# A change to a kernel

A Trainium2 kernel in raw Bass. Each change is traced through the code before it is run; then its result is given, and at the end why.

## The inputs

From the reference program:

~~~python
D_MODEL = 1024
BATCH = 1
SEQ = 1024
DEPTH = 2
DEC_BATCH = 8
DEC_SEQ = 8
PAST_LEN = 8192
PAGE_SIZE = 128
N_EVEN = (DEPTH + 1) // 2
N_ODD = DEPTH // 2
HG_HEADS = 4
HG_KDIM = 128
HG_VDIM = D_MODEL // 2 // HG_HEADS
HG_QDIM = HG_HEADS * HG_KDIM
HG_WIDTH = HG_HEADS * HG_VDIM
MLA_HEADS = 4
QK_NOPE = 128
QK_ROPE = 64
V_HEAD = 128
Q_LORA = 384
KV_LORA = 256
LAT_DIM = KV_LORA + QK_ROPE
MLA_WIDTH = MLA_HEADS * V_HEAD
MLA_SCALE = (QK_NOPE + QK_ROPE) ** -0.5
ROPE_THETA = 10000.0
Q_BLOCK = 128
NEG_BIG = -1e30
TINY = 1e-30
GLA_HEADS = 4
GLA_KEY = D_MODEL // 2
GLA_VAL = D_MODEL
GLA_HK = GLA_KEY // GLA_HEADS
GLA_HV = GLA_VAL // GLA_HEADS
GATE_RANK = 16
GATE_TAU = 16.0
D_FF = 4 * D_MODEL
CHUNK = 64
EPS = 1e-6
EVEN_SPLIT = [HG_QDIM, HG_QDIM, HG_WIDTH, HG_WIDTH, Q_LORA, KV_LORA, QK_ROPE]
EVEN_COLS = sum(EVEN_SPLIT)
ODD_SPLIT = [GLA_KEY, GLA_KEY, GLA_VAL, GLA_VAL, GATE_RANK]
ODD_COLS = sum(ODD_SPLIT)
kernel_name = 'hybrid_hgrn2_mla_gla_decode_step'
~~~

The reference program's inputs, by name, type and shape:

~~~text
x_prompt: float32 [1, 1024, 1024]
x_sample: float32 [8, 8, 1024]
cache_mla: float32 [1, 640, 128, 320]
state_hgrn: float32 [1, 8, 4, 128, 128]
state_gla: float32 [1, 8, 4, 128, 256]
page_table: int32 [8, 64]
norm_mix: float32 [2, 1024]
norm_mlp: float32 [2, 1024]
norm_final: float32 [1024]
w_in_even: float32 [1, 1024, 2752]
lower_bounds: float32 [1, 512]
hgrn_norm: float32 [1, 128]
q_norm: float32 [1, 384]
w_uq: float32 [1, 384, 768]
kv_norm: float32 [1, 256]
w_uk: float32 [1, 4, 256, 128]
w_uv: float32 [1, 4, 256, 128]
w_out_even: float32 [1, 1024, 1024]
w_in_odd: float32 [1, 1024, 3088]
w_alpha2: float32 [1, 16, 512]
b_alpha: float32 [1, 512]
gla_norm: float32 [1, 256]
w_out_odd: float32 [1, 1024, 1024]
w_up: float32 [2, 1024, 4096]
w_down: float32 [2, 4096, 1024]
~~~

## The kernel

This version passes the check below. Parts that the changes do not touch are left out, as marked.

~~~python
import math
from contextlib import ExitStack
import numpy as np
import concourse.bass as bass
from concourse import mybir
F32 = mybir.dt.float32
F32R = mybir.dt.float32r
I32 = mybir.dt.int32
ACT = mybir.ActivationFunctionType
ALU = mybir.AluOpType
AX = mybir.AxisListType
P = 128
D = 1024
KD = D // P
SEQ = 1024
NB, TS = 8, 8
NS = NB * TS
T = SEQ + NS
HEADS = 4
# ... lines 20 to 24 left out
Q_LORA, KV_LORA, ROPE = 384, 256, 64
# ... lines 26 to 28 left out
ROPE_THETA = 10000.0
NEG = -1e30
EPS = 1e-6
# ... lines 32 to 37 stand in the diff
PRODUCTS = (1, 2, 6, 5, 7, 3, 4)
class Kit:
    pass
class Stage:
    def __init__(self, nc, name):
        self.nc, self.name, self.stack, self.sems = nc, name, ExitStack(), []
    def __enter__(self):
        return self
    def __exit__(self, *a):
        self.stack.__exit__(*a)
        self.nc.clear_and_free_semaphores(self.sems)
        self.nc.all_engine_barrier()
    def sb(self, name, shape, dt=F32):
        return self.stack.enter_context(self.nc.sbuf_tensor(f"{self.name}_{name}", shape, dt))
# ... lines 52 to 55 left out
    def ps(self, name, shape, dt=F32):
        return self.stack.enter_context(self.nc.psum_tensor(f"{self.name}_{name}", shape, dt))
    def sem(self, name):
        self.sems.append(self.nc.alloc_semaphore(f"{self.name}_{name}"))
        return self.sems[-1]
# ... lines 61 to 68 left out
def mm3(pe, out, w_hi, w_lo, x_hi, x_lo, first, last, onto=False):
# ... lines 70 to 72 left out
def keep_running(pe, K, bank, count):
    for _ in range(count):
        pe.matmul(bank[:, 0:P], K.ident[:], K.ident[:], start=True, stop=True)
# ... lines 76 to 78 left out
def load_stage(nc, K, following, second):
    with Stage(nc, "load") as s:
        filled = s.sem("filled")
        K.const_in, K.first_in, K.second_in = (s.carried(n) for n in ("const_in", "first_in", "second_in"))
        K.x_in = [s.carried(f"x_in{k}") for k in range(KD)]
        block = s.block()
# ... lines 85 to 87 left out
        def _(sp):
            load_following(sp, K, following, K.first_in)
            fetch(sp, 1)
            sp.dma_start(K.acc[:, 0:KD * P].rearrange("p (k n) -> p k n", n=P), second).then_inc(K.second_in, 16)
# ... lines 92 to 104 left out
def store_stage(nc, K):
    with Stage(nc, "store") as s:
# ... lines 107 to 113 left out
        block = s.block()
# ... lines 115 to 151 left out
        def _(sp):
            sp.dma_start(weight[:], K.norm_final.rearrange("(a d) -> a d", a=1).broadcast_to([P, D])).then_inc(weight_in, 16)
# ... lines 154 to 162 left out
    def __init__(self, s, K, sq, own=None):
        self.K, self.sq, self.own = K, sq, own
# ... lines 165 to 185 left out
        for c, (t0, tn) in enumerate(self.SUMS):
# ... lines 187 to 195 left out
        self.K, self.sq = K, sq
# ... lines 197 to 214 left out
class FirstWeights:
# ... lines 216 to 218 left out
    def half(self, i):
        return [v[:, i * 512:(i + 1) * 512] for v in self.views]
# ... lines 221 to 235 left out
    for c, (t0, tn) in chunks:
# ... lines 237 to 241 left out
    for c, (t0, tn) in chunks:
        pe.matmul(bank[c][:, 0:tn], w_lo[:, k, :], x_hi[:, k, t0:t0 + tn], start=False, stop=False)
    pe.wait_ge(xlo_done, k + 1)
    for c, (t0, tn) in chunks:
# ... lines 246 to 269 left out
def mlp_stage(nc, K, name, norm, w_up, w_down, following):
    PAIRS, HALF = FF // (2 * P), T // 2
    C = HALF // 2
    N = len(PRODUCTS)
    at = {p: n for n, p in enumerate(PRODUCTS)}
    BLOCKS, GROUPS = PAIRS // 2, KD // 2
# ... lines 276 to 285 left out
    STEPS = STEPS_UP + len(DOWN)
# ... lines 287 to 293 left out
    with Stage(nc, name) as s:
# ... lines 295 to 303 left out
        X = [s.ps(f"X{i}", [P, 2, 512]) for i in range(2)]
        Y, Z = s.ps("Y", [P, 2, 512]), s.ps("Z", [P, 2, 512])
# ... lines 306 to 318 left out
        block = s.block()
# ... lines 320 to 392 left out
        FIRST_FORMS = {1: (0, 0), 2: (1, 0), 3: (1, 1), B12: (0, 1)}
# ... lines 394 to 461 left out
        def _(act):
# ... lines 463 to 470 left out
            def w_high(i):
                src, sums_needed = source(i)
# ... lines 473 to 485 left out
                act.activation(slot(i)[0], src, ACT.Copy).then_inc(whi_done, 1)
            def x_high(p):
                n = place[p]
                for kt in range(4):
                    if p in FIRST_FORMS:
                        odd, half = FIRST_FORMS[p]
                        k = 2 * kt + odd
                        act.activation(f_hi[:, n, kt, :], x_part(k, half), ACT.Copy, scale=w_norm(k)).then_inc(xhi_done, 1)
# ... lines 494 to 653 left out
        def _(dve):
# ... lines 655 to 658 left out
            def x_low(p):
                n = place[p]
                for kt in range(4):
                    dve.wait_ge(xhi_done, 4 * HIGHS.index(p) + kt + 1)
                    if p in FIRST_FORMS:
                        odd, half = FIRST_FORMS[p]
# ... lines 665 to 670 left out
            def plain_out(m, n):
                part = PARTS[n]
                bank, b, half = {"11": (X[0], b11, 0), "21": (Y, b21, 0), "12": (Z, b12, 1), "22": (X[1], b22, 1)}[part]
# ... lines 674 to 690 left out
            def c_relu(m, p):
                b, half, n = {2: (b11, 0, 0), 7: (b22, 1, 1), 3: (b12, 1, 2)}[p]
# ... lines 693 to 723 left out
            def down_add(v, p):
                i = step_down[v, p]
                g = v % GROUPS
                bank, k, half = {1: (X[v % 2], 0, 0), 2: (Y, 0, 0), 6: (X[v % 2], 0, 1), 5: (Z, 1, 1), 7: (X[v % 2], 1, 1),
# ... lines 728 to 818 left out
        def _(pe):
# ... lines 820 to 893 left out
            for v, p in DOWN:
# ... lines 895 to 897 left out
                of, q = {1: (v - 2, 4), 2: (v - 1, 2), 6: (v, 1), 5: (v - 1, 3), 7: (v, 6), 3: (v, 5), 4: (v, 7)}[p]
                if of >= 0:
                    pe.wait_ge(added, step_down[of, q] - STEPS_UP + 1)
                else:
                    pe.wait_ge(read, 4 * (PAIRS + of) + {4: 4, 2: 1, 3: 3}[q])
# ... lines 903 to 913 left out
def even_stage(nc, K, M):
    GROUPS = [("q", i) for i in range(HEADS)] + [("cq", i) for i in range(3)] + [("ckv", i) for i in range(2)] + [("kr", 0)]
# ... lines 916 to 925 left out
    with Stage(nc, "even") as s:
# ... lines 927 to 929 left out
        bank = [[s.ps(f"bank{i}{c}", [P, 512]) for c in range(NC)] for i in range(2)]
# ... lines 931 to 947 left out
        first = FirstWeights(s, K.first, *(v[:, 0].rearrange("p k n -> p (k n)") for v in (w_hi, w_lo)), hi_done, lo_done)
        s.take_over([K.const_in, K.first_in, K.second_in, *K.x_in])
        second = K.acc[:, 0:KD * P].rearrange("p (k n) -> p k n", n=P)
        block = s.block()
# ... lines 952 to 956 left out
        def _(sp):
# ... lines 958 to 970 left out
            for g in range(2, N + 2):
# ... lines 972 to 974 left out
                if g == 4:
                    for dst, src in ((M.cos, K.c_cos), (M.sin, K.c_sin), (M.rot, K.c_rot), (M.diag, K.c_causal)):
                        sp.dma_start(dst[:], src).then_inc(const_in, 16)
# ... lines 978 to 985 left out
        def _(act):
            def split(g):
                i = g % 2
                act.activation(w_hi[:, i, :, :], second if g == 1 else raw[i], ACT.Copy).then_inc(hi_done, 1)
# ... lines 990 to 1041 left out
        def _(dve):
            first.low(dve, 0)
            for k in range(KD):
# ... lines 1045 to 1048 left out
                if k == 3:
                    dve.wait_ge(hi_done, 2)
                    dve.tensor_tensor(w_lo[:, 1, :, :], second, r32(w_hi[:, 1, :, :]), ALU.subtract).then_inc(lo_done, 1)
# ... lines 1052 to 1136 left out
def latent_stage(nc, K, M):
# ... lines 1138 to 1157 left out
    with Stage(nc, "latent") as s:
# ... lines 1159 to 1171 left out
        block = s.block()
# ... lines 1173 to 1175 left out
        def wait_filled(eng, name):
            eng.wait_ge(filled, at[name] + 1)
        def wait_read(eng, name):
            eng.wait_ge(read_dve if USES[at[name]][1] == "D" else read_act, read_at[name])
        def pairs(ap):
# ... lines 1181 to 1190 left out
        def _(pool):
            for k in range(3):
                pool.wait_ge(whi_done, 2 * k + 2)
                pool.tensor_tensor(w_lo[:, k, 0:4, :], M.w_uq[:, k, :, 0:P], r32(w_hi[:, k, 0:4, :]), ALU.subtract)
                pool.tensor_tensor(pairs(w_lo[:, k:k + 1, 4:6, :]), M.w_uq[:, k:k + 1, :, P:192],
                                   pairs(r32(w_hi[:, k:k + 1, 4:6, :])), ALU.subtract).then_inc(wlo_done, 1)
        @block.tensor
        def _(pe):
# ... lines 1199 to 1208 left out
            def queries(g):
# ... lines 1210 to 1360 left out
def ask_for_rows(pool, K, M, slot, step, j, done):
    of = bass.IndirectOffsetOnAxis(ap=M.index[:, 4 * step + j:4 * step + j + 1], axis=0)
# ... lines 1363 to 1375 left out
def prompt_attention_stage(nc, K, M):
# ... lines 1377 to 1384 left out
    with Stage(nc, "pattn") as s:
# ... lines 1386 to 1390 left out
        S = [s.ps(f"S{i}", [P, SEQ]) for i in range(2)]
        PT = s.ps("PT", [P, 8, P])
        O = [s.ps(f"O{i}", [P, 512]) for i in range(2)]
# ... lines 1394 to 1398 left out
        M.levels = K.first[:].bitcast(I32).rearrange("p (l t) -> p l t", l=len(LEVELS) + 1)
# ... lines 1400 to 1406 left out
        block = s.block()
        @block.sync
        def _(sp):
            sp.dma_start(pages[:], K.page_table.broadcast_to([P, NB * PAGES])).then_inc(table_in, 16)
            sp.dma_start(unit[:], K.c_unit).then_inc(table_in, 16)
# ... lines 1412 to 1417 left out
            sp.dma_start(M.levels, K.c_levels).then_inc(ends, 16)
# ... lines 1419 to 1423 left out
        def _(pool):
            parts = M.index.shape[1] * P // pages.shape[1] // 8
            pool.wait_ge(table_in, 32)
            for n in range(parts):
                of = slice(32 * n, 32 * n + 32)
# ... lines 1429 to 1513 left out
        def _(pe):
            def score(n):
# ... lines 1516 to 1525 left out
                for c, (k0, kn) in enumerate(chunks):
                    side = own if not wide(n) else c
                    of = slice(ROPE * side, ROPE * side + ROPE)
# ... lines 1529 to 1564 left out
def even_mix_stage(nc, K, M, following):
    Q = HEADS * TS
    GR, BL = 4, 4
    STEPS = NB * PAGES // (GR * BL)
    PER = STEPS // NB
    GROUPS = STEPS * GR
# ... lines 1571 to 1581 left out
    C = SEQ // P
    L, LS, UC = len(LEVELS) + 1, 4, 4
# ... lines 1584 to 1623 left out
    with Stage(nc, "mix") as s:
# ... lines 1625 to 1642 left out
        state, s0 = s.sb("state", [P, C, P]), s.sb("s0", [P, NB, P])
        v_own = s.sb("v_own", [NS, NB, P])
        pages = nc.alloc_sbuf_tensor_at("mix_pages", [P, NB * P], I32, offset=nc.sbuf_base - 4 * NB * P)[NS:NS + 1, 0:NB * PAGES]
        levels, starts, own = M.levels, K.acc, s.sb("own", [NS, NB])
# ... lines 1647 to 1650 left out
        S, O, HB = s.ps("S", [P, 2, 512]), s.ps("O", [P, 512]), s.ps("HB", [P, C, P])
        S_both = S[:, :, 0:256]
        pair = [O[0:NS, 256:256 + NS], O[0:NS, 256 + NS:256 + 2 * NS]]
# ... lines 1654 to 1667 left out
        cleared, following_in = s.sem("cleared"), s.sem("following_in")
# ... lines 1669 to 1672 left out
        q_dec_made, k_dec_made, diffed, decayed, x_made, paired, a_out = (s.sem(n) for n in (
# ... lines 1674 to 1678 left out
        block = s.block()
        def row(base, h):
            return slice(base + h * P, base + (h + 1) * P)
        def half(ap, m, second):
            n = ap.shape[-1]
            return ap.rearrange("p (n m) -> p n m", m=2 * m)[:, :, m:2 * m] if second else \
                ap.rearrange("p (n m) -> p n m", m=2 * m)[:, :, 0:m]
# ... lines 1686 to 1709 left out
        def _(sp):
# ... lines 1711 to 1713 left out
            def store_s0(h):
                sp.wait_ge(us_out, 2 * h + 2)
                sp.dma_start(K.hgrn_sample[:, h, :, :].rearrange("b k v -> k b v"), s0[:]).then_inc(s0_stored, 16)
# ... lines 1717 to 1719 left out
            def next_state(h):
                sp.wait_ge(s0_stored, 16 * h)
                sp.dma_start(s0[:], K.state_hgrn[0][:, h, :, :].rearrange("b k v -> k b v")).then_inc(s0_in, 16)
# ... lines 1723 to 1733 left out
            def next_query(h):
                sp.wait_ge(x_made, 7 * h + 7)
                sp.wait_ge(paired, L * h + 1)
# ... lines 1737 to 1774 left out
            sp.wait_ge(a_out, L * HEADS)
            load_following(sp, K, following, following_in)
            sp.wait_ge(x_made, 7 * HEADS)
            sp.wait_ge(paired, L * HEADS)
# ... lines 1779 to 1793 left out
        def _(pool):
# ... lines 1795 to 1819 left out
            def own_values(h):
# ... lines 1821 to 1823 left out
                pool.tensor_tensor(v_own[:], v_tok[0:NS, C:C + 1, :].broadcast_to([NS, NB, P]),
                                   own[:].unsqueeze(2).broadcast_to([NS, NB, P]), ALU.mult).then_inc(own_made, 1)
# ... lines 1826 to 1842 left out
            pool.memset(a[:], 0.0).then_inc(cleared, 1)
# ... lines 1844 to 1854 left out
        def _(pe):
# ... lines 1856 to 1910 left out
            def value(step):
# ... lines 1912 to 1916 left out
                for h in range(HEADS):
                    if 2 * (step + 1) == SLOTS * h + 16 - LEAD:
                        pe.wait_ge(h_o_out, h + 1)
                    if h and 2 * (step + 1) == SLOTS * h + 4 - LEAD:
                        pe.wait_ge(a_out, L * h + 1)
# ... lines 1922 to 1935 left out
            def level(h, li):
                if li == 0:
                    if h:
                        pe.wait_ge(k_ready, h)
                        pe.wait_ge(q_ready, h)
                        pe.wait_ge(h_o_out, h)
                    first, second = hk, hq
                else:
                    pe.wait_ge(x_made, 7 * h + li)
                    pe.wait_ge(a_out, L * h + li)
                    first = second = x[(li - 1) % 2]
                for c in range(C):
                    t = slice(c * P, (c + 1) * P)
                    end = pe.matmul(HB[:, c, :], first[:, t], second[:, t], start=True, stop=True)
                if li < LS:
                    before = SLOTS * h - LEAD - 1 + (6 + li if li else first_level_at(h))
                    if before // 2:
                        pe.wait_ge(gathered, before // 2)
                    end = pe.matmul(pair[li % 2], first[:, SEQ:T], second[:, SEQ:T], start=True, stop=True)
                end.then_inc(paired, 1)
# ... lines 1956 to 1963 left out
            def head_values(h):
                pe.wait_ge(a_out, L * h + L)
# ... lines 1966 to 2041 left out
        def _(act):
# ... lines 2043 to 2065 left out
            def sigmoids(h):
                if h:
                    act.wait_ge(f_in, 16 * h)
                if h:
                    act.wait_ge(x_made, 7 * h)
                    act.wait_ge(k_dec_made, h)
                    act.wait_ge(paired, L * (h - 1) + 1)
# ... lines 2073 to 2079 left out
            def gate_sigmoid(h):
                act.wait_ge(gate_in, 16 * h + 16)
                act.wait_ge(paired, L * h + L)
# ... lines 2083 to 2094 left out
            def decays(h, n):
# ... lines 2096 to 2098 left out
                act.activation(half(d, LEVELS[n], True), half(d, LEVELS[n], True), ACT.Exp).then_inc(decayed, 1)
# ... lines 2100 to 2117 left out
            def head_out(h):
                act.wait_ge(a_out, L * h + L)
# ... lines 2120 to 2201 left out
        def _(dve):
# ... lines 2203 to 2268 left out
            def scale(h, n):
# ... lines 2270 to 2275 left out
                if n >= 2:
                    dve.wait_ge(paired, L * h + n)
                dve.tensor_tensor(half(x[z][:, 0:w], d, False), half(dec[:, z, 0:w], d, False),
                                  half(hk[:, 0:w], d, False), ALU.mult)
                dve.tensor_tensor(half(x[z][:, 0:w], d, True), half(dec[:, z, 0:w], d, True),
                                  half(hq[:, 0:w], d, True), ALU.mult).then_inc(x_made, 1)
            def keep(h, li):
                dve.wait_ge(paired, L * h + li + 1)
                if li == 0:
                    if h:
                        dve.wait_ge(h_valued, 2 * h)
                    for g in range(2):
                        dve.copy_predicated(a[:, 4 * g:4 * g + 4, :], levels[:, 0:1, :].broadcast_to([P, 4, P]),
                                            HB[:, 4 * g:4 * g + 4, :])
                    return
                d = LEVELS[li - 1]
                n = P // (2 * d)
                dve.wait_ge(a_out, L * h + li)
                end = dve.copy_predicated(
                    a[:, 0:C, :].rearrange("p c (n m) -> p c n m", m=2 * d)[:, :, :, d:2 * d],
                    half(levels[:, li, :], d, True).unsqueeze(1).broadcast_to([P, C, n, d]),
                    HB[:].rearrange("p c (n m) -> p c n m", m=2 * d)[:, :, :, d:2 * d])
                if li >= LS:
                    end.then_inc(a_out, 1)
            def keep_pair(h, li):
                if li == 0:
                    dve.copy_predicated(a[0:NS, C, 0:NS], levels[0:NS, 0, 0:NS], pair[0]).then_inc(a_out, 1)
                    return
                d = LEVELS[li - 1]
                dve.copy_predicated(half(a[0:NS, C, 0:NS], d, True), half(levels[0:NS, li, 0:NS], d, True),
                                    half(pair[li % 2], d, True)).then_inc(a_out, 1)
# ... lines 2307 to 2407 left out
            dve.wait_ge(cleared, 1)
# ... lines 2409 to 2431 left out
def odd_stage(nc, K, G, following):
    GROUPS = [("R", 0), ("R", 1), ("A", 0), ("R", 2), ("R", 3), ("R", 4)]
# ... lines 2434 to 2445 left out
    LS = 4
# ... lines 2447 to 2465 left out
    with Stage(nc, "odd") as s:
# ... lines 2467 to 2469 left out
        bank = [[s.ps(f"bank{i}{c}", [P, 512]) for c in range(NC)] for i in range(2)]
# ... lines 2471 to 2484 left out
        G.z_stored = [16 * len([g for g in range(N) if g != GATE and place(g) % ZB == i]) for i in range(ZB)]
        G.v_stored = [(z_out[place(at["V", i]) % ZB], 16 * (place(at["V", i]) // ZB + 1)) for i in range(2)]
# ... lines 2487 to 2489 left out
        diffed, decayed, form_made, last_made, scan_in = (s.sem(n) for n in (
            "diffed", "decayed", "form_made", "last_made", "scan_in"))
        form_out = [s.sem(f"form_out{i}") for i in range(DB)]
        following_in, cleared = s.sem("following_in"), s.sem("cleared")
        first = FirstWeights(s, K.first, *(v[:, 0].rearrange("p k n -> p (k n)") for v in (w_hi, w_lo)), hi_done, lo_done)
        block = s.block()
        wv = K.w_in_odd[0].rearrange("(k p) n -> p k n", p=P)
        def half(ap, m, second):
            return ap.rearrange("p (n m) -> p n m", m=2 * m)[:, :, m:2 * m] if second else \
                ap.rearrange("p (n m) -> p n m", m=2 * m)[:, :, 0:m]
# ... lines 2500 to 2508 left out
        def _(sp):
# ... lines 2510 to 2523 left out
            def load_scan():
# ... lines 2525 to 2528 left out
                    sp.wait_ge(z_out[n % ZB], 16 * (n // ZB + 1))
                for n in range(G.FB):
# ... lines 2531 to 2537 stand in the diff
            sp.wait_ge(cleared, 2)
            for j in range(QUARTERS):
                sp.dma_start(w2[j * GATE_COLS:j * GATE_COLS + GATE_RANK, :], K.w_alpha2[0]).then_inc(gate_in, 16)
            with nc.allow_non_contiguous_dma(reason="a column of b_alpha for each head, once"):
# ... lines 2542 to 2558 left out
            sp.wait_ge(scan_in, 16 * (G.FB + 3))
            sp.wait_ge(following_in, 16)
        @block.scalar
        def _(act):
# ... lines 2563 to 2576 left out
            def decay(h, n):
# ... lines 2578 to 2587 left out
                act.activation(half(d, LEVELS[n], True), half(d, LEVELS[n], True), ACT.Exp).then_inc(decayed, 1)
# ... lines 2589 to 2617 left out
        def _(dve):
# ... lines 2619 to 2630 left out
            def evacuate(g, c):
# ... lines 2632 to 2641 left out
                src = bank[g % 2][c]
# ... lines 2643 to 2659 left out
            def scale(h, n):
# ... lines 2661 to 2667 left out
                if n == Q_DEC:
                    C = SEQ // P
# ... lines 2670 to 2676 left out
                dve.tensor_tensor(half(d, m, True), half(d, m, True), half(q[:, 0:w], m, True), ALU.mult).then_inc(form_made, 1)
# ... lines 2678 to 2685 left out
        def _(pool):
            def split(g):
                i = g % 2
                if g == GATE:
                    pool.wait_ge(raw_in[i], 16 * (g // 2 + i))
                    pool.tensor_tensor(w_gate[:, :, 0:GATE_RANK], raw[i][:, :, 0:GATE_RANK],
                                       K.norms[:, 2, :].unsqueeze(2).broadcast_to([P, KD, GATE_RANK]), ALU.mult).then_inc(lo_done, 1)
# ... lines 2693 to 2712 left out
            pool.memset(w2[:], 0.0).then_inc(cleared, 1)
            pool.memset(w_gate[:, :, GATE_RANK:GATE_COLS], 0.0).then_inc(cleared, 1)
# ... lines 2715 to 2721 left out
        def _(pe):
# ... lines 2723 to 2734 left out
            def gate():
                rows = KD // QUARTERS
                pe.wait_ge(cleared, 2)
# ... lines 2738 to 2765 left out
            keep_running(pe, K, logits[0], 5)
def gla_stage(nc, K, G):
    VC = 2
    V = VC * P
    C = SEQ // P
    L, LS = len(LEVELS) + 1, 4
    ITEMS, FB, RB = L + 1, G.FB, 5
    QW = 32
# ... lines 2774 to 2779 stand in the diff
        return 4 if p < HEADS else 0
    def update_slot(p):
        return 5 if p < HEADS else 1
# ... lines 2783 to 2788 left out
    def banks_in_order():
        uses = []
        for p in range(HEADS + 1):
            for i in range(SLOTS):
# ... lines 2793 to 2796 left out
                if p and i == sample_slot(p):
                    uses.append((("os", p - 1, 0), "A"))
# ... lines 2799 to 2809 left out
    at = {name: n for n, (name, _) in enumerate(USES)}
# ... lines 2811 to 2815 left out
    with Stage(nc, "gla") as s:
        f = G.f
        v, early_gate = s.sb("v", [P, VC, T]), s.sb("gate", [P, VC, T])
        k_dec, q_dec = s.sb("k_dec", [P, T]), s.sb("q_dec", [P, T + QW - TS])
# ... lines 2820 to 2835 stand in the diff
            "paired", "a_out", "s_made", "o_read", "o_summed", "own_made", "us_made"))
        rstd_out, gate_made, normed, final = (s.sem(n) for n in ("rstd_out", "gate_made", "normed", "final"))
        state_stored = s.sem("state_stored")
        s0_stored, last_gate_in = [s.sem(f"s0_stored{i}") for i in range(2)], s.sem("last_gate_in")
        s.take_over(G.z_out)
        block = s.block()
        def half(ap, m, second):
            return ap.rearrange("p (n m) -> p n m", m=2 * m)[:, :, m:2 * m] if second else \
                ap.rearrange("p (n m) -> p n m", m=2 * m)[:, :, 0:m]
# ... lines 2845 to 2852 left out
        def wait_filled(eng, name):
            eng.wait_ge(filled, at[name] + 1)
        def wait_read(eng, name):
            eng.wait_ge(read_dve if USES[at[name]][1] == "D" else read_act, read_at[name])
        def item(h, i):
            return f[:, (ITEMS * h + i) % FB, :]
        def wait_item(eng, h, i):
# ... lines 2860 to 2865 stand in the diff
        def _(sp):
            def load_item(h, i):
                n = ITEMS * h + i
                before_h, before = divmod(n - FB, ITEMS)
                sp.wait_ge(paired, L * before_h + max(before - 1, 0) + 1)
                if i < 2:
                    dst, src = item(h, i), K.z[rows((G_K, G_Q)[i], h), :]
                else:
                    w = T if i - 1 < LS else SEQ
                    dst, src = item(h, i)[:, 0:w], K.forms[h, i - 2, :, 0:w]
                sp.dma_start(dst, src).then_inc(f_in[n % FB], 16)
# ... lines 2877 to 2883 left out
            def load_queries(h):
                if h:
                    sp.wait_ge(filled, at["os", h - 1, 0] + 1)
                sp.dma_start(q_dec[:, 0:T], K.forms[h, Q_DEC, :, :]).then_inc(q_in, 16)
            def load_gate(h):
                if h + 1 == HEADS:
                    sp.wait_ge(paired, L * HEADS)
# ... lines 2891 to 2894 left out
            def load_s0(h):
                if h >= 2:
                    sp.wait_ge(s0_stored[h % 2], 16 * (h // 2))
                sp.dma_start(s0[:, h % 2, :, :], K.state_gla[0][:, h, :, :].rearrange("b k v -> k b v")).then_inc(s0_in, 16)
# ... lines 2899 to 2923 left out
        def _(pool):
            with nc.allow_non_contiguous_dma(reason="norm weights, once"):
                pool.dma_start(w_norm[:], K.gla_norm[0].rearrange("(c p) -> p c", p=P)).then_inc(norm_in, 16)
            for i in range(2):
                pool.memset(a[:, i, :, :], 0.0).then_inc(cleared, 1)
            pool.memset(q_dec[:, T:], 0.0).then_inc(cleared, 1)
            pool.tensor_tensor(own4[:], own[:, 0:4], own[:, 4:8], ALU.add).then_inc(own4_made, 1)
            def own_values(h):
# ... lines 2932 to 2938 left out
                pool.tensor_tensor(v_own[:], v_tok[0:NS, C:C + 1, :].broadcast_to([NS, 4, V]),
                                   own4[:].unsqueeze(2).broadcast_to([NS, 4, V]), ALU.mult).then_inc(own_made, 1)
# ... lines 2941 to 2948 left out
            def store_s0(h):
                pool.wait_ge(us_made, 4 * h + 4)
                pool.dma_start(K.gla_sample[:, h, :, :].rearrange("b k v -> k b v"), s0[:, h % 2, :, :]).then_inc(s0_stored[h % 2], 16)
# ... lines 2952 to 2966 left out
        def _(pe):
# ... lines 2968 to 2971 left out
            def level(h, li):
                if li == 0:
                    wait_item(pe, h, 0)
                    wait_item(pe, h, 1)
                    first, second = item(h, 0), item(h, 1)
# ... lines 2977 to 2990 stand in the diff
                    b = bank(("k", h, g))
                    for n in range(4 if g < 2 else 1):
# ... lines 2993 to 3015 left out
            def values(h, part):
                vc, side = part // 2, part % 2
                b = bank(("o", h, part))
                pe.wait_ge(a_out, L * h + L)
                pe.wait_ge(q_in, 16 * h + 16)
                for n in range(4):
                    c = 4 * side + n
                    out, of = b[:, n * P:(n + 1) * P], slice(vc * P, (vc + 1) * P)
# ... lines 3024 to 3028 left out
            def sample_queries(h):
                b = bank(("oq", h, 0))
                pe.wait_ge(cleared, 3)
# ... lines 3032 to 3039 left out
            def sample_values(h):
                b = bank(("os", h, 0))
                pe.wait_ge(a_out, L * h + L)
                wait_read(pe, ("oq", h, 0))
                own_rows = K.ident[:].rearrange("p (j n) -> p j n", n=QW)[:, :, 0:TS]
                for vc in range(VC):
                    out, of = b[:, vc * NS:(vc + 1) * NS], slice(vc * P, (vc + 1) * P)
                    pe.matmul(out, v_tok[0:NS, C, of], a[0:NS, h % 2, C, 0:NS], start=True, stop=False)
                    for m in range(2):
                        end = pe.matmul(out[:, m * 4 * TS:(m + 1) * 4 * TS].rearrange("p (j n) -> p j n", n=TS), o_turned[:, m, of],
# ... lines 3050 to 3058 left out
            def means(h):
                pe.wait_ge(o_summed, h + 1)
                for c, (t0, tn) in enumerate(CHUNKS):
                    pe.matmul(bank(("m", h, c))[:, 0:tn], K.ones[:], early_sq[:, 0, t0:t0 + tn], start=True, stop=True
                              ).then_inc(filled, 1)
            for p in range(HEADS + 1):
# ... lines 3065 to 3072 stand in the diff
                        sample_values(p - 1)
                    if p < HEADS and i == slot_of("k", p):
# ... lines 3075 to 3077 left out
                    if p < HEADS and i == slot_of("v", p):
                        turn_values(p)
                    if 0 < p < HEADS and i == 6:
# ... lines 3081 to 3087 stand in the diff
                vc, side = part // 2, part % 2
                b, t = bank_of(("o", h, part)), slice(side * 512, side * 512 + 512)
                wait_filled(act, ("o", h, part))
# ... lines 3091 to 3096 left out
            def sample_out(h):
                b = bank_of(("os", h, 0))[:, 0:VC * NS].rearrange("p (c t) -> p c t", c=VC)
                wait_filled(act, ("os", h, 0))
                if h == HEADS - 1:
                    act.wait_ge(paired, L * HEADS)
                act.activation(o_of(h)[:, :, SEQ:T], b, ACT.Copy)
                act.activation(sq_of(h)[:, :, SEQ:T], b, ACT.Square).then_inc(read_act, 1)
                wait_read(act, ("os", h, 0))
# ... lines 3105 to 3116 left out
            def copy_values(h):
                if h:
                    wait_filled(act, ("os", h - 1, 0))
# ... lines 3120 to 3140 left out
            def queries_out(h):
                wait_filled(act, ("oq", h, 0))
                if h:
                    wait_filled(act, ("os", h - 1, 0))
                act.activation(o_turned[:].rearrange("p m v -> p (m v)"), bank_of(("oq", h, 0))[:], ACT.Copy).then_inc(read_act, 1)
            for p in range(HEADS + 1):
                for i in range(SLOTS):
# ... lines 3148 to 3157 left out
                    if p and i == (6 if p < HEADS else 0):
                        gate_silu(p - 1)
                    if 0 < p < HEADS and i == 7:
# ... lines 3161 to 3190 stand in the diff
                    wait_filled(dve, ("o", h - 1, 3))
                for c in range(groups[0] * UC, (groups[-1] + 1) * UC):
                    if c % UC == 0:
# ... lines 3194 to 3205 left out
            def sample_states(h):
                wait_filled(dve, ("os", h, 0))
                for j in range(4):
                    wait_filled(dve, ("S", h, j))
                    m, g = j // 2, j % 2
                    for n in range(2):
                        bi = 4 * g + 2 * m + n
                        end = dve.scalar_tensor_tensor(out=s0[:, h % 2, bi, :], in0=s0[:, h % 2, bi, :],
# ... lines 3214 to 3229 left out
                    dve.tensor_tensor(K.xT[:, VC * h + c, :], o_of(h)[:, c, :], gate_of(h)[:, c, :], ALU.mult).then_inc(final, 1)
            def sum_last_squares():
                sq = G.last_sq
# ... lines 3233 to 3242 stand in the diff
                        sample_states(p - 1)
                    if p >= 2 and i == 0:
                        normalise(p - 2)
# ... lines 3246 to 3248 left out
def even_out_stage(nc, K, M, following):
    N, GR = KD, 4
# ... lines 3251 to 3255 left out
    with Stage(nc, "evenout") as s:
# ... lines 3257 to 3265 left out
        bank = [[s.ps(f"bank{i}{c}", [P, 512]) for c in range(NC)] for i in range(2)]
        A, B = s.ps("A", [P, 512]), s.ps("B", [P, 512])
# ... lines 3268 to 3275 left out
        first = FirstWeights(s, K.first, *(v[:, 0].rearrange("p k n -> p (k n)") for v in (w_hi, w_lo)), hi_done, lo_done)
        block = s.block()
# ... lines 3278 to 3347 left out
        def _(dve):
# ... lines 3349 to 3358 left out
            dve.tensor_tensor(part[:].rearrange("b (j q) -> b j q", q=Q), maxima,
                              top[:].unsqueeze(1).broadcast_to([NB, GR + 1, Q]), ALU.subtract).then_inc(merged, 1)
# ... lines 3361 to 3369 left out
            dve.tensor_tensor(weight[:].rearrange("b (j q) -> b j q", q=Q), weight[:].rearrange("b (j q) -> b j q", q=Q),
                              total[:, 1:2, :].broadcast_to([NB, GR + 1, Q]), ALU.mult).then_inc(weighed, 1)
# ... lines 3372 to 3377 left out
            dve.tensor_tensor(sel[:], M.fold[:].unsqueeze(1).broadcast_to([P, NB, Q]),
                              share[:].unsqueeze(2).broadcast_to([P, NB, Q]), ALU.mult).then_inc(shared, 1)
            low(2)
            dve.wait_ge(pn_turned, 1)
            dve.tensor_copy(pnT[:].rearrange("t b q -> t (b q)"), B[0:NS, 0:NB * Q]).then_inc(pn_out, 1)
            low(3)
            dve.wait_ge(joined, 1)
            dve.tensor_copy(ot[:, 1, :], B[:, 0:KV_LORA]).then_inc(joined_out, 1)
            low(4)
            dve.wait_ge(ot_made, 1)
            dve.tensor_copy(outT[:, 1, :, :].rearrange("p h (b t) -> p b h t", b=NB),
                            B[:, 0:NB * Q].rearrange("p (b h t) -> p b h t", b=NB, h=HEADS)).then_inc(ot_out, 1)
# ... lines 3390 to 3485 left out
        bank = [[s.ps(f"bank{i}{c}", [P, 512]) for c in range(NC)] for i in range(2)]
# ... lines 3487 to 3494 left out
        first = FirstWeights(s, K.first, *(v[:, 0].rearrange("p k n -> p (k n)") for v in (w_hi, w_lo)), hi_done, lo_done)
        block = s.block()
# ... lines 3497 to 3634 left out
def first_mixers(nc, K, between, following):
    with ExitStack() as stack:
        M = Kit()
        def keep(on, name, shape, dt=F32):
            return on.enter_context(nc.sbuf_tensor(f"mla_{name}", shape, dt))
# ... lines 3640 to 3643 left out
        M.HQ, M.LOGF, M.HK, M.HB, M.SIG = 0, 1, 2, 3, 6
        M.lb = keep(stack, "lb", [P, 5, HEADS])
        M.lat, M.index = keep(stack, "lat", [P, M.AHEAD, 4 * LAT]), keep(stack, "index", [P, NB * PAGES // 4], I32)
        with ExitStack() as prompt:
            M.diag = keep(prompt, "diag", [P, P])
            M.w_uq, M.wuk = keep(prompt, "w_uq", [P, 3, HEADS, 192]), keep(prompt, "wuk", [P, 2 * HEADS, P])
            M.cos, M.sin, M.rot = (keep(prompt, n, [P, w]) for n, w in (("cos", T), ("sin", T), ("rot", P)))
            even_stage(nc, K, M)
            M.ckv, M.kpe = K.xT[:, 3:5, :], K.xT[:, 5, :]
            M.rows, M.qn, M.qpe = (keep(prompt, n, w) for n, w in (
                ("rows", [P, 8, LAT]), ("qn", [P, HEADS, T]), ("qpe", [P, 2, T])))
            M.kn, M.v = keep(prompt, "kn", [P, HEADS, SEQ]), keep(prompt, "v", [P, 8, HEADS * P])
# ... lines 3656 to 3658 left out
        M.fold, M.acc = keep(stack, "fold", [P, Q]), keep(stack, "acc", [P, NB, KV_LORA])
        M.m, M.den = keep(stack, "m", [P, NB * M.PER]), keep(stack, "den", [P, NB * M.PER])
        M.pn, M.m_new, M.den_new = keep(stack, "pn", [Q, NB, NS]), keep(stack, "m_new", [Q, NB]), keep(stack, "den_new", [Q, NB])
        even_mix_stage(nc, K, M, between)
        even_out_stage(nc, K, M, following)
def second_mixer(nc, K, between, following):
    with ExitStack() as stack:
        G = Kit()
        def keep(name, shape, dt=F32):
            return stack.enter_context(nc.sbuf_tensor(f"gla_{name}", shape, dt))
# ... lines 3669 to 3676 stand in the diff
        gla_stage(nc, K, G)
        odd_out_stage(nc, K, G, following)
def program(nc, K):
    with ExitStack() as stack:
        def keep(name, shape, dt=F32):
            return stack.enter_context(nc.sbuf_tensor(name, shape, dt))
        K.xT = keep("xT", [P, KD, T])
        K.ident, K.ones = keep("ident", [P, P]), keep("ones", [P, P])
        K.norms, K.eps = keep("norms", [P, 4, KD]), keep("eps", [P, 1])
        K.first, K.acc = keep("first", [P, KD * P]), keep("acc", [P, T])
# ... lines 3687 to 3696 left out
def constants():
    f = np.float32
    pos = np.concatenate([np.arange(SEQ)] + [PAGES * P + np.arange(TS)] * NB)
    inv = (ROPE_THETA ** (-np.arange(ROPE // 2) / (ROPE // 2))).astype(f)
    ang = (pos.astype(f)[None, :] * inv[:, None]).astype(np.float64)
    cos = np.tile(np.cos(ang), (4, 1)).astype(f)
    sin = np.tile(np.concatenate([-np.sin(ang), np.sin(ang)]), (2, 1)).astype(f)
    rot = np.zeros((P, P), f)
    rot[np.arange(P) ^ (ROPE // 2), np.arange(P)] = 1
    i = np.arange(P)
    s, t = i[:, None], i[None, :]
    causal = np.where(t <= s, 0, NEG).astype(f)
    tok, row = np.arange(NS), np.arange(HEADS * TS)
    seen = ((tok[None, None, :] // TS == np.arange(NB)[None, :, None])
            & (tok[None, None, :] % TS <= (row % TS)[:, None, None]))
    pairs = [s == t] + [(s // (2 * m) == t // (2 * m)) & (s % (2 * m) < m) & (t % (2 * m) >= m) for m in LEVELS]
    starts = np.ones((P, T), f)
    starts[:, 0:SEQ:P] = 0
# ... lines 3715 to 3720 stand in the diff
    rows = np.concatenate([x_prompt[0], x_sample.reshape(NS, D)])
    return rows.reshape(T, KD, P).transpose(2, 1, 0)
def norm_columns(norm_mix, norm_mlp):
    return np.stack([norm_mix[0], norm_mlp[0], norm_mix[1], norm_mlp[1]]).reshape(4, KD, P).transpose(2, 0, 1)
def turned_pages(cache):
    pages = cache[0].reshape(-1, 32, 2, 2, LAT).transpose(0, 4, 3, 2, 1).reshape(-1, LAT, P)
    out = np.empty((pages.shape[0], P, LAT), cache.dtype)
# ... lines 3728 to 3734 left out
def bind(nc, a, o):
    K = Kit()
    K.x_prompt, K.x_sample = a["x_prompt"][0], a["x_sample"].rearrange("b t d -> (b t) d")
    K.cache, K.page_table = a["cache_mla"][0], a["page_table"].rearrange("(a b) p -> a (b p)", a=1)
    K.cache_turned, K.cache_values = a["cache_turned"], a["cache_values"]
    K.state_hgrn, K.state_gla = a["state_hgrn"], a["state_gla"]
    K.norm_mix, K.norm_mlp, K.norm_final = a["norm_mix"], a["norm_mlp"], a["norm_final"]
    K.w_in_even, K.w_out_even, K.w_in_odd, K.w_out_odd = a["w_in_even"], a["w_out_even"], a["w_in_odd"], a["w_out_odd"]
    K.w_up, K.w_down, K.w_uq, K.w_uk, K.w_uv = a["w_up"], a["w_down"], a["w_uq"], a["w_uk"], a["w_uv"]
    K.q_norm, K.kv_norm, K.hgrn_norm, K.gla_norm = a["q_norm"], a["kv_norm"], a["hgrn_norm"], a["gla_norm"]
# ... lines 3745 to 3751 stand in the diff
    K.forms = nc.dram_tensor("forms", [HEADS, len(LEVELS) + 2, P, T], F32, kind="Internal").ap()
    K.hidden = nc.dram_tensor("hidden", [len(PRODUCTS), FF // (2 * P), P, T // 2], F32, kind="Internal").ap()
    K.x_save = nc.dram_tensor("residual", [P, KD, T], F32, kind="Internal").ap()
    K.y_prompt, K.y_sample = o["y_prompt"][0], o["y_sample"].rearrange("b t d -> (b t) d")
    K.rows_prompt = o["mla_rows_prompt"][0, 0]
    K.rows_sample = o["mla_rows_sample"][0].rearrange("b t c -> (b t) c")
    K.hgrn_prompt, K.hgrn_sample = o["hgrn_state_prompt"][0, 0], o["hgrn_state_sample"][0]
    K.gla_prompt, K.gla_sample = o["gla_state_prompt"][0, 0], o["gla_state_sample"][0]
    return K
def kernel(**inputs):
# ... lines 3762 to 3764 left out
    arrays = {f"in_{n}": np.ascontiguousarray(x) for n, x in {
# ... lines 3766 to 3774 left out
~~~

## The check

Each version is built for the chip and then run in the instruction-level simulator with its race detector on. The run must end, and the outputs must be finite and agree with the reference within bounds. A version can fail by a data race, a semaphore race, a deadlock, NaN or inf, wrong values, a read of memory that it has not written, or a refusal by the build. The simulator fills memory that was never written with NaN and refuses most reads of bytes that still belong to an earlier tile. The race detector takes semaphore waits and drains, with what follows from them, as order. Queue order serves between TensorE's matmuls and transposes, except in the row-tile case below; on another engine it does not order a compute instruction's write after an earlier compute instruction's read, whatever the distance. It also counts as data races, when nothing orders them, two engines on one PSUM bank and 32-partition quadrant, reads included; two matmuls from different row tiles of one tiling mode into one bank and quadrant; and two Pool instructions in which different Q7 cores both read or both write the same 16 partitions, the cores being counted from each operand's start partition. A wait on an engine's compute instruction covers its earlier compute instructions. Most reads of SBUF or PSUM bytes last written under another tensor's name are refused, padding included.

## Change 1, to the kernel above

~~~diff
--- before.py
+++ after.py
@@ -32,6 +32,7 @@
 TINY = 1e-30
 GATE_RANK, GATE_TAU = 16, 16.0
 LEVELS = [1, 2, 4, 8, 16, 32, 64]
+B, NEAR = 32, 6
 Z_Q, Z_F, Z_I, Z_G, Z_CQ, Z_CKV, Z_KR = 0, 512, 1024, 1536, 2048, 2432, 2688
 G_Q, G_K, G_V, G_R, G_A = 0, 512, 1024, 2048, 3072
 Z_ROWS = 3072
@@ -2531,7 +2532,7 @@
                     src = K.z[column(at["KQ"[n], 0]):column(at["KQ"[n], 0]) + P, :] if n < 2 else \
                         K.forms[0, n - 2, :, 0:width(n - 2)]
                     sp.dma_start(G.f[:, n, 0:src.shape[-1]], src).then_inc(scan_in, 16)
-                sp.dma_start(G.levels, K.c_levels).then_inc(scan_in, 16)
+                sp.dma_start(G.levels, K.c_blocks).then_inc(scan_in, 16)
             load(1)
             sp.dma_start(K.x_save, K.xT[:]).then_inc(scan_in, 16)
             sp.dma_start(G.own[:], K.c_own).then_inc(scan_in, 16)
@@ -2774,6 +2775,10 @@
     K_DEC, Q_DEC = len(LEVELS), len(LEVELS) + 1
     UC = 512 // V
     SLOTS = L
+    QUADS, LB = P // B, 3
+    GROUPS = ((0, 1), (2, 3, 4), (5, 6), (7,))
+    GROUP_AT = {0: 0, 2: 1, 4: 2, 6: 3}
+    COLUMN = (0, 288, 0, 144, 288, 0, 128, 0)
     def value_slot(p, part):
         return part if p < HEADS else part + 2
     def sample_slot(p):
@@ -2820,16 +2825,16 @@
         o_turned = s.sb("o_turned", [P, 2, V])
         early_o, early_sq, rstd = s.sb("o", [P, 2, VC, T]), s.sb("sq", [P, VC, T]), G.rstd
         k_tok, v_tok = s.sb("k_tok", [P, C + 1, P]), s.sb("v_tok", [P, C + 1, V])
-        a = s.sb("a", [P, 2, C + 1, P])
+        a, near = s.sb("a", [P, 2, C + 1, P]), s.sb("near", [P, C + 1, B])
         state, s0 = s.sb("state", [P, C, V]), s.sb("s0", [P, 2, NB, V])
         v_own = s.sb("v_own", [NS, 4, V])
         levels, own, last_dec = G.levels, G.own, G.last_dec
         own4, w_norm = s.sb("own4", [NS, 4]), G.w_norm
-        HB, PB = s.ps("HB", [P, C, P]), s.ps("PB", [P, 512])
+        scores = [s.ps(f"L{i}", [P, 512]) for i in range(LB)]
         ring = [s.ps(f"R{i}", [P, 512]) for i in range(RB)]
-        pair = [PB[0:NS, 0:NS], PB[0:NS, NS:2 * NS]]
         f_in = [s.sem(f"f_in{i}") for i in range(FB)]
         norm_in, cleared, own4_made = s.sem("norm_in"), s.sem("cleared"), s.sem("own4_made")
+        wiped, near_cleared = s.sem("wiped"), s.sem("near_cleared")
         k_in, v_in, q_in, gate_in, s0_in = (s.sem(n) for n in ("k_in", "v_in", "q_in", "gate_in", "s0_in"))
         filled, read_act, read_dve = s.sem("filled"), s.sem("read_act"), s.sem("read_dve")
         paired, a_out, s_made, o_read, o_summed, own_made, us_made = (s.sem(n) for n in (
@@ -2860,6 +2865,17 @@
             n = ITEMS * h + i
             if n >= FB:
                 eng.wait_ge(f_in[n % FB], 16 * (n // FB))
+        def tiles_of(li):
+            return C + 1 if li < LS else C
+        def width_of(li):
+            return B if li == 0 else LEVELS[li - 1] if li >= NEAR else B // 2
+        def level_out(h, li):
+            g = next(n for n, of in enumerate(GROUPS) if li in of)
+            w, n = width_of(li), tiles_of(li)
+            bank = scores[(len(GROUPS) * h + g) % LB]
+            return bank[:, COLUMN[li]:COLUMN[li] + n * w].rearrange("p (c m) -> p c m", m=w)
+        def group_end(n):
+            return L * (n // len(GROUPS)) + GROUPS[n % len(GROUPS)][-1] + 1
         def rows(base, h, width=P):
             return slice(base + h * width, base + (h + 1) * width)
         @block.sync
@@ -2977,14 +2993,29 @@
                 else:
                     wait_item(pe, h, li + 1)
                     first = second = item(h, li + 1)
-                if L * h + li:
-                    pe.wait_ge(a_out, L * h + li)
-                for c in range(C):
-                    t = slice(c * P, (c + 1) * P)
-                    end = pe.matmul(HB[:, c, :], first[:, t], second[:, t], start=True, stop=True)
-                if li < LS:
-                    end = pe.matmul(pair[li % 2], first[:, SEQ:T], second[:, SEQ:T], start=True, stop=True)
+                out = level_out(h, li)
+                for c in range(tiles_of(li)):
+                    for j in range(QUADS if c < C else NS // B):
+                        t0, d = c * P + j * B, LEVELS[li - 1]
+                        if li == 0:
+                            queries = second[:, t0:t0 + B]
+                        elif li < NEAR:
+                            queries = half(second[:, t0:t0 + B], d, True)
+                        elif j * B % (2 * d) < d:
+                            end_first = c * P + (j * B // (2 * d) * 2 + 1) * d
+                            queries = second[:, end_first:end_first + d]
+                        else:
+                            continue
+                        end = pe.matmul(out[j * B:(j + 1) * B, c, :], first[:, t0:t0 + B], queries, start=True, stop=True)
                 end.then_inc(paired, 1)
+            def levels_of(h, g):
+                n = len(GROUPS) * h + g
+                if n < LB:
+                    pe.wait_ge(wiped, LB)
+                else:
+                    pe.wait_ge(a_out, group_end(n - LB))
+                for li in GROUPS[g]:
+                    level(h, li)
             def turn_keys(h):
                 pe.wait_ge(k_in, 16 * h + 16)
                 for g in range(3):
@@ -3065,8 +3096,8 @@
                 for i in range(SLOTS):
                     if p and i == sample_slot(p):
                         sample_queries(p - 1)
-                    if p < HEADS:
-                        level(p, i)
+                    if p < HEADS and i in GROUP_AT:
+                        levels_of(p, GROUP_AT[i])
                     if p and 0 <= i - value_slot(p, 0) < 4:
                         values(p - 1, i - value_slot(p, 0))
                     if p and i == sample_slot(p):
@@ -3081,7 +3112,7 @@
                         means(p - 1)
                     if state_groups(p, i):
                         chunk_states(p, state_groups(p, i))
-            keep_running(pe, K, HB[:, 0, :], 6)
+            keep_running(pe, K, scores[0], 6)
         @block.scalar
         def _(act):
             def value_out(h, part):
@@ -3161,30 +3192,45 @@
                         roots(p - 1)
         @block.vector
         def _(dve):
-            def keep(h, li):
+            def keep_near(h, li):
                 dve.wait_ge(paired, L * h + li + 1)
+                src, n, d = level_out(h, li), tiles_of(li), LEVELS[li - 1]
+                if L * h + li:
+                    dve.wait_ge(a_out, L * h + li)
+                else:
+                    dve.wait_ge(near_cleared, 1)
+                if li == 0:
+                    dve.copy_predicated(near[:], levels[:, 0:1, :].broadcast_to([P, n, B]), src).then_inc(a_out, 1)
+                    return
+                dve.copy_predicated(
+                    near[:, 0:n, :].rearrange("p c (n m) -> p c n m", m=2 * d)[:, :, :, d:2 * d],
+                    half(levels[:, li, :], d, True).unsqueeze(1).broadcast_to([P, n, B // (2 * d), d]),
+                    src.rearrange("p c (n m) -> p c n m", m=d)).then_inc(a_out, 1)
+            def spread(h):
                 a_h = a[:, h % 2, :, :]
-                if li == 0:
-                    if h >= 2:
-                        wait_filled(dve, ("os", h - 2, 0))
+                dve.wait_ge(a_out, L * h + NEAR)
+                if h >= 2:
+                    wait_filled(dve, ("os", h - 2, 0))
+                else:
+                    dve.wait_ge(cleared, h + 1)
+                for j in range(QUADS):
+                    n = C + 1 if j < NS // B else C
+                    block = slice(j * B, (j + 1) * B)
+                    dve.tensor_copy(a_h[block, 0:n, block], near[block, 0:n, :])
+            def keep_far(h, li):
+                dve.wait_ge(paired, L * h + li + 1)
+                a_h, src, d = a[:, h % 2, :, :], level_out(h, li), LEVELS[li - 1]
+                for s0 in range(0, P, 2 * d):
+                    end = dve.tensor_copy(a_h[s0:s0 + d, 0:C, s0 + d:s0 + 2 * d], src[s0:s0 + d, :, :])
+                end.then_inc(a_out, 1)
+            def keep_group(h, g):
+                for li in GROUPS[g]:
+                    if li < NEAR:
+                        keep_near(h, li)
                     else:
-                        dve.wait_ge(cleared, h + 1)
-                    for g in range(2):
-                        dve.copy_predicated(a_h[:, 4 * g:4 * g + 4, :], levels[:, 0:1, :].broadcast_to([P, 4, P]),
-                                            HB[:, 4 * g:4 * g + 4, :])
-                    dve.copy_predicated(a_h[0:NS, C, 0:NS], levels[0:NS, 0, 0:NS], pair[0]).then_inc(a_out, 1)
-                    return
-                d = LEVELS[li - 1]
-                n = P // (2 * d)
-                dve.wait_ge(a_out, L * h + li)
-                end = dve.copy_predicated(
-                    a_h[:, 0:C, :].rearrange("p c (n m) -> p c n m", m=2 * d)[:, :, :, d:2 * d],
-                    half(levels[:, li, :], d, True).unsqueeze(1).broadcast_to([P, C, n, d]),
-                    HB[:].rearrange("p c (n m) -> p c n m", m=2 * d)[:, :, :, d:2 * d])
-                if li < LS:
-                    end = dve.copy_predicated(half(a_h[0:NS, C, 0:NS], d, True), half(levels[0:NS, li, 0:NS], d, True),
-                                              half(pair[li % 2], d, True))
-                end.then_inc(a_out, 1)
+                        if li == NEAR:
+                            spread(h)
+                        keep_far(h, li)
             def states(h, groups):
                 if h and groups[0] == 0:
                     dve.wait_ge(state_stored, 16 * h)
@@ -3233,10 +3279,13 @@
                 wait_read(dve, ("o", HEADS - 1, 2))
                 for t in (slice(0, 512), slice(SEQ, T)):
                     dve.tensor_tensor(sq[:, 0, t], sq[:, 0, t], sq[:, 1, t], ALU.add)
+            dve.memset(near[:], 0.0).then_inc(near_cleared, 1)
+            for i in range(LB):
+                dve.memset(scores[i][:], 0.0).then_inc(wiped, 1)
             for p in range(HEADS + 1):
                 for i in range(SLOTS):
-                    if p < HEADS:
-                        keep(p, i)
+                    if p < HEADS and i in GROUP_AT:
+                        keep_group(p, GROUP_AT[i])
                     if state_groups(p, i):
                         states(p, state_groups(p, i))
                     if p and i == update_slot(p):
@@ -3669,8 +3718,7 @@
         G.FB = 8
         G.f, G.starts = keep("f", [P, G.FB, T]), keep("starts", [P, T])
         G.last_dec, G.own = keep("last_dec", [P, HEADS, SEQ // P + NB]), keep("own", [NS, NB])
-        L = len(LEVELS) + 1
-        G.levels = G.starts[:, 0:L * P].bitcast(I32).rearrange("p (l t) -> p l t", l=L)
+        G.levels = G.starts[:, 0:NEAR * B].bitcast(I32).rearrange("p (l t) -> p l t", l=NEAR)
         G.w_norm, G.rstd = keep("w_norm", [P, 2]), keep("rstd", [P, T])
         G.last_gate, G.last_sq, G.last_o = (G.f[:, i:i + 2, :] for i in (0, 2, 4))
         odd_stage(nc, K, G, between)
@@ -3715,6 +3763,7 @@
     starts[:, SEQ::TS] = 0
     return dict(c_ident=np.eye(P, dtype=f), c_cos=cos, c_sin=sin, c_rot=rot, c_causal=causal,
                 c_newmask=np.where(seen, 0, NEG).astype(f), c_levels=np.stack(pairs, 1).astype(np.int32),
+                c_blocks=np.stack([np.tile(m[0:B, 0:B], (P // B, 1)) for m in pairs[0:NEAR]], 1).astype(np.int32),
                 c_starts=starts, c_own=(tok[:, None] // TS == np.arange(NB)[None, :]).astype(f),
                 c_unit=(i % 32).astype(f)[:, None])
 def turned_tokens(x_prompt, x_sample):
@@ -3745,7 +3794,7 @@
     K.lower_bounds, K.w_alpha2, K.b_alpha = a["lower_bounds"], a["w_alpha2"], a["b_alpha"]
     K.c_ident, K.c_cos, K.c_sin, K.c_rot, K.c_causal = a["c_ident"], a["c_cos"], a["c_sin"], a["c_rot"], a["c_causal"]
     K.c_newmask, K.c_levels, K.c_starts, K.c_own = a["c_newmask"], a["c_levels"], a["c_starts"], a["c_own"]
-    K.c_unit = a["c_unit"]
+    K.c_unit, K.c_blocks = a["c_unit"], a["c_blocks"]
     K.x_turned, K.c_norms = a["x_turned"], a["c_norms"]
     K.z = nc.dram_tensor("projections", [Z_ROWS, T], F32, kind="Internal").ap()
     K.mix = nc.dram_tensor("mixed", [D, T], F32, kind="Internal").ap()
~~~

### Trace

1. The diff, in order.
 - Globals: `B, NEAR = 32, 6`.
 - `load_scan` loads `K.c_blocks` in place of `K.c_levels`.
 - `gla_stage` gains `QUADS`, `LB`, `GROUPS`, `GROUP_AT` and `COLUMN`.
 - `near` is a new SBUF tensor. HB and PB give way to three one-bank tensors `scores`. `wiped` and `near_cleared` are new semaphores.
 - Helpers `tiles_of`, `width_of`, `level_out`, `group_end`.
 - PE `level` makes 32-row blocks into `scores`, and its `a_out` wait moves to `levels_of`, once a group.
 - `keep_running` uses `scores[0]`.
 - DVE `keep` becomes `keep_near`, `spread`, `keep_far` and `keep_group`. DVE memsets are added.
 - `G.levels` shrinks to [P, 6, 32]; `c_blocks` is made and bound.

2. Do the mask shapes agree? `np.tile(m[0:B, 0:B], (4, 1))` is [128, 32]; six stacked on axis 1 give [128, 6, 32]. `G.levels` is 192 words of `starts`, viewed as [P, 6, 32]. They agree. The place where the constants become inputs is left out.

3. PSUM space and columns. Three score banks and RB = 5 ring banks make 8, the whole of PSUM. Group 0: level 0 has 9 tiles of 32, columns 0 to 288; level 1 has 9 of 16, 288 to 432. Group 1: 0 to 144, 144 to 288, and level 4 with 8 tiles, 288 to 416. Group 2: level 5 at 0 to 128, level 6 (8 of 32) at 128 to 384. Group 3: level 7, 8 of 64, 0 to 512. No columns overlap and each group fits 2 KiB.

4. Indices of the matmuls. Level 6 has d = 32: j = 0 gives queries from 32, j = 2 gives (1*2+1)*32 = 96. Level 7 has d = 64: j = 0 and 1 both give 64. These are the right halves. Stationary operands have 128 rows and 32 columns, outputs start at 0, 32, 64 or 96: column tiles of one row tile, so the PE writes do not conflict with one another. For levels 1 to 5 the moving operand is [P, n, d] and the output [32, 16]; element counts match at 16. Whether the builder demands equal dims is not printed, so it stays a small open risk.

5. First wait on the banks. `levels_of(0, 0)` has n = 0 < 3, so `pe.wait_ge(wiped, LB)`; the DVE memsets are issued before the loop. Group n = 3 waits for `group_end(0)` = 0 + 1 + 1 = 2, which is both levels of group 0. n = 4 waits for group_end(1) = 5, n = 15 for group_end(12) = 26. Reuse of a bank by a later group is therefore ordered after the DVE reads of the earlier one.

6. What orders accesses within one group? `level_out` picks `scores[(len(GROUPS) * h + g) % LB]`, so levels 0 and 1 of head 0 both lie in scores[0]. PE runs `for li in GROUPS[g]: level(h, li)`. Level 0 issues its matmuls and ends with `end.then_inc(paired, 1)`, so paired = 1. Level 1 follows at once: `wait_item(pe, h, 2)` has n = 2 < FB = 8 and waits for nothing, and the old `pe.wait_ge(a_out, L * h + li)` is removed. Its 34 matmuls (4 blocks by 8 tiles, and 2) write columns 288 to 432 of scores[0], in all four quadrants.

7. The reader meanwhile. `keep_near(0, 0)` waits `paired >= L*0 + 0 + 1 = 1`, then `near_cleared`, then runs `copy_predicated(near[:], ..., src)` with src = scores[0], columns 0 to 288, partitions 0 to 127. It does not wait for paired = 2. So the DVE reads scores[0] while PE's level-1 matmuls write scores[0], quadrants 0 to 3, with no semaphore either way. Disjoint columns do not help: the Trainium skill's PSUM page says a collision goes by bank and 32-partition quadrant, whatever the address, and that semaphores should guard it so.

8. Might something else order the pair? DVE's `near_cleared` is its own memset, before the loop. PE meets no `a_out` wait until group 3. `wait_item` for later heads waits on `f_in`, filled by loads that wait on `paired`, a PE count, not on DVE's reads. So nothing closes it. It recurs in group 1 (levels 2, 3 and 4 in scores[1]: `keep_near(0, 2)` waits paired = 3 while levels 3 and 4 are written) and in group 2 (`keep_near(0, 5)` against level 6).

9. The remaining places. `spread` waits a_out 8h + 6, so all near writes are complete. Next head's `keep_near(h+1, 0)` waits a_out 8h + 8, incremented by `keep_far`, issued behind `spread` on the same engine; a wait covers earlier instructions, so that overwrite is ordered.

10. Bytes of tile 8 in partitions 64 to 127 are never written by PE; the wipe gives zeros and later stale finite values. `spread` copies tile 8 only for j < 2, so they do not reach `a`. The far copies write quarters off the diagonal, disjoint from the blocks of `spread`; parts above 64 that nobody writes keep the zeros of the Pool memset, under `cleared`. For h >= 2 `("os", h-2, 0)` orders the overwrite after PE's reads, and `spread` precedes `keep_far`, so the wait covers both.

11. `keep_running(pe, K, scores[0], 6)` writes the bank of group 15 (15 % 3 = 0). `values(3, ...)` before it waits a_out = 32, the last `keep_far`, so that write is ordered.

12. Deadlock: group 3 at slot 6 needs a_out 2, produced by `keep_group(0, 0)` at slot 0, which needs only paired 2. No cycle shows in the printed lines; the order of SP's loads is partly left out.

13. Weighing. The bank conflict of steps 6 and 7 has no ordering on any schedule and appears in the first group of the first head. The shape question of step 4 is possible only at the build, and slight. The forecast is that the race detector reports DVE's read of scores[0] against PE's next-level matmul, a data race.

Verdict before the run: it fails with a data race (chance of passing: 5 in 100).

### Result

The version failed with a data race.

~~~text
PsumBankConflict: PSUM bank conflict (core 0): DVE READ(gla_L0) and the earlier PE WRITE(gla_L0) both use PSUM bank 0, partitions 0-31, and nothing orders them: the earlier instruction is PE instruction #12888 and engine DVE is only synchronized with PE instructions through #12867.
Prior Instruction I-27601 :  PE Matmult out=[dt.float32@gla_L0_set+368:[[512, 32], [1, 16]]] in=[dt.float32@gla_f_set+2817:[[8704, 128], [2, 16]], dt.float32@gla_f_set+2816:[[8704, 128], [1, 32]]] start_tensor_calc=True stop_tensor_calc=True tile_size=(128, 32) tile_position=(0, 0) 
Current Instruction I-29294 : DVE CopyPredicated wait:S[gla_near_cleared]>=1 out=[dt.float32@gla_near_set:[[288, 128], [1, 288]]] in=[dt.int32@gla_starts_set:[[1088, 128], [0, 9], [1, 32]], dt.float32@gla_L0_set:[[512, 128], [1, 288]]]  update:S[gla_a_out]++1
~~~

## Trying a fix

Steps 6 and 7 found it. #12867 ends level 0; #12888 is level 1's 21st matmul, tile 5, block 0, column 288 + 5*16 = 368. The DVE read knows only the former. A wait for the whole group in `keep_group` also covers groups 1 and 2.

~~~diff
--- before.py
+++ after.py
@@ -3225,4 +3225,5 @@
                 end.then_inc(a_out, 1)
             def keep_group(h, g):
+                dve.wait_ge(paired, group_end(len(GROUPS) * h + g))
                 for li in GROUPS[g]:
                     if li < NEAR:
~~~

Each group's DVE reads now follow all its PE writes; `levels_of` already orders the bank's next writes after those reads. PE needs no `a_out` from inside a group before finishing it, so head 0 waits for 2, 5, 7 and 8 without a printed cycle. No space or count changes. The partly omitted SP load order could still hide a deadlock, and the simulation stopped early enough that another race or wrong values could remain; both seem less likely than a pass. Chance of passing: 84 in 100.

The patched version passed the check.

The patched version passed, which bears out the cause; it was not run on a chip. The patch cures the fault: every DVE read of a score bank now follows the last matmul of its group. It gives up the overlap of those reads with the same group's later matmuls, which one shared bank does not allow. The waits on `paired` in `keep_near` and `keep_far` stay and are now redundant. The pass also removes the forecast's doubt about SP's load order, a guess at left-out lines, for this check.

## Why change 1 failed

The rule that decides is that two engines conflict by bank and 32-partition quadrant, whatever the address. It comes from the Trainium skill's PSUM page.

Before the change the DVE also waited level by level, but PE's `pe.wait_ge(a_out, L * h + li)` held each level's writes until the previous reads had finished.

The page reports `PSUM_COLLISION` and mostly wrong data for a matmul overlapping a VectorE read, so a chip is exposed whenever the two overlap in time (not run).

The trace in hindsight. The forecast was right, and steps 6 and 7 decided it.

The result settles step 4's doubt about unequal operand dims: the build took the whole kernel, since the run began, and the patched version keeps the same matmuls. As printed, the reported matmul would not show it: its moving pattern, [2, 16], has as many dims as its output, [1, 16]. Step 2 left the place where `c_blocks` becomes an input to unseen lines, and step 12 did the same for SP's load order. The failing run stops too early to test steps 9 to 12; the patched version keeps those lines and meets no fault there.

To carry over. When a change packs several producer steps into one PSUM bank and waits once per group on the writer's side, check that each read is ordered against every write of the group in the bank and quadrants it reads, since disjoint columns there still conflict. A wait by the reader for the last such write does this, and so does a wait by the writer for each read before its next write, as the kernel had before.
